# Conditioned transformer layer: two SwiGLU blocks around retention and window attention

A Trainium2 kernel in Tile, and a series of changes to it. Each change is traced through the code, then its result is given.

The kernel runs one layer on 256 tokens of width 2048: a SwiGLU block, a mixing block with retention and sliding-window attention, a second SwiGLU block and a final norm; the three blocks are modulated by rows of `modc` that are computed from `c` and `w_ada`. Most float32 products are split into high and low F32R parts, and `products` adds three partial matmuls per block into PSUM banks of 512 columns. The first 16 gate and up chunks of the first SwiGLU block are built in four groups of input blocks (`bounds` 0, 2, 6, 12, 16), with partial sums kept in `part_of(n)` between groups and the last two chunks of a group kept in their banks. `conditioning` is a generator that `tick` advances beside the matmuls. Tile orders the engines by data and slots, SP runs in program order, and some sections hold TensorE, VectorE and ScalarE to program order too.

## The inputs

The reference program's inputs, by name, type and shape:

~~~text
x: float32 [1, 256, 2048]
c: float32 [1, 2048]
w_ada: float32 [1, 2048, 18432]
b_ada: float32 [1, 18432]
norm_ffn1: float32 [1, 2048]
w_ffn1_gu: float32 [1, 2048, 11264]
w_ffn1_down: float32 [1, 5632, 2048]
norm_mix: float32 [1, 2048]
w_in: float32 [1, 2048, 13312]
w_ret_branch: float32 [1, 2048, 2048]
w_swa_branch: float32 [1, 2048, 2048]
w_out: float32 [1, 2048, 2048]
sinks: float32 [1, 32]
norm_ffn2: float32 [1, 2048]
w_ffn2_gu: float32 [1, 2048, 11264]
w_ffn2_down: float32 [1, 5632, 2048]
norm_final: float32 [2048]
~~~

## The kernel

This version passes the check below. Parts that the changes do not touch are left out, as marked.

~~~python
from contextlib import ExitStack
import numpy as np
import concourse.bass as bass
import concourse.tile as tile
from concourse import mybir
from concourse._compat import with_exitstack
F32 = mybir.dt.float32
F32R = mybir.dt.float32r
U16 = mybir.dt.uint16
AF = mybir.ActivationFunctionType
ALU = mybir.AluOpType
AX = mybir.AxisListType
PSUM = bass.MemoryType.PSUM
P = 128
S = 256
D = 2048
DFF = 5632
NT = S // P
KD = D // P
KF = DFF // P
CH = 512
KB = 4
EPS = 1e-6
RAWS = 4
EARLY = 8
RH, RDK, RDV = 8, 128, 256
QH, KVH, HD = 32, 8, 64
O_RQ, O_RK, O_RV, O_RG = 0, 1024, 2048, 4096
O_SQ, O_SK, O_SV, O_GR, O_GS = 6144, 8192, 8704, 9216, 11264
C_ID = 0
C_COS = C_ID + P
C_SIN = C_COS + NT * 64
C_MASK = C_SIN + NT * 64
C_DEC = C_MASK + 3 * P
C_END = C_DEC + RH * 2 * P
def constants():
    f = np.float32
    half = RDK // 2
    inv = f(1.0) / (f(10000.0) ** (np.arange(half, dtype=f) / f(half)))
    ang = (np.arange(S, dtype=f)[:, None] * inv[None, :]).astype(f)
    cos = np.cos(ang.astype(np.float64)).astype(f).reshape(NT, P, half)
    sin = np.sin(ang.astype(np.float64)).astype(f).reshape(NT, P, half)
    i = np.arange(P)
    causal = np.where(i[None, :] <= i[:, None], 0.0, -1e30).astype(f)
    before = np.where(i[None, :] > i[:, None], 0.0, -1e30).astype(f)
    lg = np.log(1.0 - 2.0 ** (-5.0 - np.arange(RH, dtype=np.float64)))
    dq = i[None, :] - i[:, None]
    dec = np.zeros((P, RH, 2, P))
    for h in range(RH):
        dec[:, h, 0] = np.where(dq >= 0, np.exp(lg[h] * np.maximum(dq, 0)), 0.0)
        dec[:, h, 1] = np.exp(lg[h] * (dq + P))
    dec *= RDK**-0.5
    return np.ascontiguousarray(
        np.concatenate(
            [
                np.eye(P),
                cos.transpose(1, 0, 2).reshape(P, -1),
                sin.transpose(1, 0, 2).reshape(P, -1),
                causal,
                before,
                causal,
                dec.reshape(P, -1),
            ],
            axis=1,
        ).astype(f)
    )
@with_exitstack
def layer_kernel(
    ctx: ExitStack,
    tc: tile.TileContext,
    x,
    c,
    w_ada,
    b_ada,
    norm_ffn1,
    w_ffn1_gu,
    w_ffn1_down,
    norm_mix,
    w_in,
    w_ret_branch,
    w_swa_branch,
    w_out,
    sinks,
    norm_ffn2,
    w_ffn2_gu,
    w_ffn2_down,
    norm_final,
    consts,
    out,
):
    nc = tc.nc
    ctx.enter_context(tc.manual_schedule(engines={mybir.EngineType.SP}))
    b_ada = b_ada[0]
    one = ctx.enter_context(tc.tile_pool(name="one", bufs=1))
    raws = ctx.enter_context(tc.tile_pool(name="raws", bufs=RAWS))
    wsp = ctx.enter_context(tc.tile_pool(name="wsp", bufs=3))
    asp = ctx.enter_context(tc.tile_pool(name="asp", bufs=2))
    slots = ctx.enter_context(tc.tile_pool(name="slots", bufs=4))
    tmp = ctx.enter_context(tc.tile_pool(name="tmp", bufs=5))
    flat = ctx.enter_context(tc.tile_pool(name="flat", bufs=3))
    back = ctx.enter_context(tc.tile_pool(name="back", bufs=4))
    two = ctx.enter_context(tc.tile_pool(name="two", bufs=2))
    psa = ctx.enter_context(tc.tile_pool(name="psa", bufs=4, space=PSUM))
    psm = ctx.enter_context(tc.tile_pool(name="psm", bufs=2, space=PSUM))
    psd = ctx.enter_context(tc.tile_pool(name="psd", bufs=2, space=PSUM))
    HALF = -0.5
    uid = [0]
    def nm(s):
        uid[0] += 1
        return f"{s}_{uid[0]}"
    def acc_bank():
        return psa.tile([P, CH], F32, tag="acc", name=nm("pa"))
    def bank():
        return psm.tile([P, CH], F32, tag="ps", name=nm("ps"))
    def side_bank():
        return psd.tile([P, CH], F32, tag="pd", name=nm("pd"))
    def t512():
        return tmp.tile([P, CH], F32, tag="t512", name=nm("t"))
    def a512():
        return t512()
    def slot():
        return slots.tile([P, KD * S], F32, tag="slot", name=nm("slot"))
    def small(n, tag):
        return two.tile([P, n], F32, tag=tag, name=nm(tag))
    small_c = one.tile([P, C_DEC], F32, tag="small_c", name="small_c")
    ident = small_c[:, C_ID : C_ID + P]
    c_row = one.tile([P, D], F32, tag="row", name="c_row")[0:1, :]
    nc.sync.dma_start(c_row, c)
    b_rows = b_ada.rearrange("(k p) -> k p", p=P)
    rows = t512()
    def small_loads():
        nc.scalar.dma_start(ident, consts[:, C_ID : C_ID + P])
        nc.scalar.dma_start(rows[:, P : 2 * P], b_rows[:P])
        nc.scalar.dma_start(rows[:KD, :P], norm_ffn1[0].rearrange("(k p) -> k p", p=P))
        for i, src in enumerate((norm_mix, norm_ffn2)):
            nc.gpsimd.dma_start(
                rows[i * KD : (i + 1) * KD, 3 * P :], src[0].rearrange("(k p) -> k p", p=P)
            )
        nc.gpsimd.dma_start(rows[: 9 * KD - P, 2 * P : 3 * P], b_rows[P:])
    x_sb = one.tile([P, NT, D], F32, tag="x", name="x_sb")
    eps = one.tile([P, 1], F32, tag="eps", name="eps")
    nc.vector.memset(eps, EPS)
    ones = t512()[0:1, :P]
    nc.vector.memset(ones, 1.0)
    sink_b = one.tile([P, QH], F32, tag="sink", name="sink_b")
    cact = one.tile([P, D], F32, tag="cact", name="cact")
    def spread(j):
        pt = acc_bank()
        nc.tensor.matmul(pt, ones, c_row[:, j * CH : (j + 1) * CH], start=True, stop=True)
        nc.scalar.activation(cact[:, j * CH : (j + 1) * CH], pt, AF.Silu)
    gains = one.tile([P, 3, KD], F32, tag="gains", name="gains")
    bcols = one.tile([P, 9, KD], F32, tag="bcols", name="bcols")
    all_b = bcols.rearrange("p m k -> p (m k)")
    def columns_first():
        pt = bank()
        nc.tensor.transpose(pt[:, :KD], rows[:KD, :P], ident[:KD, :KD])
        nc.tensor.transpose(pt[:, P : 2 * P], rows[:, P : 2 * P], ident)
        nc.scalar.mul(gains[:, 0, :], pt[:, :KD], HALF)
        nc.scalar.copy(all_b[:, :P], pt[:, P : 2 * P])
    def columns_rest():
        pt = bank()
        n, at = 2 * KD, 9 * KD - P
        with tc.issue_after(newest[-1]):
            nc.tensor.transpose(pt[:, :n], rows[:n, 3 * P :], ident[:n, :n])
            nc.tensor.transpose(
                pt[:, P : P + at], rows[:at, 2 * P : 3 * P], ident[:at, :at]
            )
        nc.vector.tensor_copy(gains[:, 1:, :].rearrange("p g k -> p (g k)"), pt[:, :n])
        nc.vector.tensor_copy(all_b[:, P:], pt[:, P : P + at])
        for m in (4, 7):
            nc.vector.tensor_scalar_add(bcols[:, m, :], bcols[:, m, :], 1.0)
    modc = one.tile([P, 9, KD], F32, tag="modc", name="modc")
    AQ = 4
    def ada_load(m, k, w, loads=1):
        src = w_ada[(m * KD + k) * P : (m * KD + k + 1) * P, :]
        for i in range(loads):
            at = slice(i * D // loads, (i + 1) * D // loads)
            nc.sync.dma_start(w[:, at], src[:, at])
# ... lines 179 to 190 left out
    def ada_sums():
        return two.tile([P, KD, AQ], F32, tag="sums", name=nm("sums"))
    def ada_end(m, ks, sums, i=None, passes=AQ):
        dest = modc[:, m, ks]
        if passes > 1:
            nc.vector.tensor_reduce(
                out=dest, in_=sums[:, ks, :passes], axis=AX.X, op=ALU.add
            )
            nc.vector.tensor_add(dest, dest, bcols[:, m, ks])
        else:
            nc.vector.tensor_add(dest, sums[:, ks, 0], bcols[:, m, ks])
        if i is not None:
            nc.vector.tensor_mul(dest, dest, gains[:, i, ks])
    def raw_row():
        raw = raws.tile([P, KB, CH], F32, tag="raw", name=nm("raw"))
        return raw.rearrange("p k n -> p (k n)")
    def two_rows(both=None):
        both = slot() if both is None else both
        turn = [both[:, :D], both[:, D:]]
        def place():
            turn.append(turn.pop(0))
            return turn[-1]
        return place
    def conditioning(outputs, place, behind):
        tiles = [(m, k) for m, _, _ in outputs for k in range(KD)]
        held = {}
        step = 0
        for m, gain, row in outputs:
            sums = ada_sums()
            for k in range(KD):
                for q in range(AQ):
                    for i in range(step // AQ, min((step + pace["ahead"]) // AQ + 1, len(tiles))):
                        if i not in held:
                            held[i] = place()
                            ada_load(*tiles[i], held[i])
                    if behind is not None and step < 2 * AQ:
                        with tc.issue_after(behind.ins):
                            ada_pass(k, held[step // AQ], sums, q)
                    else:
                        ada_pass(k, held[step // AQ], sums, q)
                    step += 1
                    if k == KD - 1 and q == AQ - 1:
                        ada_end(m, slice(0, KD), sums, gain)
                        if row is not None:
                            gate_out(m, row)
                    yield
    def gate_out(m, row):
        ps = bank()
        nc.tensor.transpose(ps[:KD, :P], modc[:, m, :], ident)
        flat = t512()[:KD, :P]
        nc.scalar.mul(flat, ps[:KD, :P], row)
        nc.gpsimd.dma_start(gate_d[m // 3].rearrange("(k p) -> k p", p=P), flat)
    def gate_row():
        return one.tile([P, D], F32, tag="row", name=nm("row"))
    gate_d = [tc.dram_tile([D], F32, name=f"gate_d{i}") for i in range(3)]
    def gate_load(row, m):
        return nc.gpsimd.dma_start(row, gate_d[m // 3][None, :].broadcast_to([P, D]))
    pace = {"steps": iter(()), "rate": 0.0, "due": 0.0, "behind": None}
    def set_pace(outputs, halves, place, ahead):
        assert next(pace["steps"], None) is None
        pace["steps"] = conditioning(outputs, place, pace["behind"])
        pace["rate"] = len(outputs) * KD * AQ / halves
        pace["due"] = 0.0
        pace["ahead"] = ahead
    def tick():
        pace["due"] += pace["rate"]
        while pace["due"] >= 1.0:
            pace["due"] -= 1.0
            next(pace["steps"], None)
    turns = []
    def turn_step():
        for one_turn in list(turns):
            if next(one_turn, turns) is turns:
                turns.remove(one_turn)
    def soon(one_turn):
        next(one_turn)
        turns.append(one_turn)
    side = []
    def step():
        while side:
            try:
                next(side[0])
                break
            except StopIteration:
                side.pop(0)
    def load(w, kb, c0):
        raw = raws.tile([P, KB, CH], F32, tag="raw", name=nm("raw"))
        nc.sync.dma_start(raw, w[c0 // CH, :, kb * KB : (kb + 1) * KB, :])
        return raw
    def products(banks, ah, al, wh, wl, starts, ends, halves=range(NT)):
        n = ah.shape[1]
        parts = ((ah, wh), (al, wh), (ah, wl))
        for i, (act, weights) in enumerate(parts):
            for j in range(n):
                for t in halves:
                    product = nc.tensor.matmul(
                        banks[t],
                        act[:, j, t * P : (t + 1) * P],
                        weights[:, j, :],
                        start=starts and i == 0 and j == 0,
                        stop=ends and i == 2 and j == n - 1,
                    )
        newest.append(product.ins)
        del newest[:-1]
    def split(pool, tag, src, n, hi_engine="act"):
        k = src.shape[1]
        hi = pool.tile([P, 2, n], F32R, tag=tag + "h", name=nm(tag + "h"))[:, :k, :]
        lo = pool.tile([P, 2, n], F32R, tag=tag + "l", name=nm(tag + "l"))[:, :k, :]
        cast.append(nc.scalar.copy(hi, src).ins)
        del cast[:-1]
        low.append(nc.vector.tensor_sub(lo, src, hi.bitcast(F32)).ins)
        del low[:-1]
        return hi, lo
    cast, low, newest = [], [], []
    def pair_tile():
        return asp.tile([P, 2, CH], F32, tag="a", name=nm("a"))
    class Held:
        def __init__(self):
            self.hi = one.tile([P, KD, S], F32R, tag="hh", name=nm("hh"))
            self.lo = one.tile([P, KD, S], F32R, tag="hl", name=nm("hl"))
        def pair(self, k2):
            return self.hi[:, 2 * k2 : 2 * k2 + 2, :], self.lo[:, 2 * k2 : 2 * k2 + 2, :]
    class Whole:
        def __init__(self, tiles):
            self.tiles = tiles
        def pair(self, k2, home=None):
            t = self.tiles[k2 * 2 // KD]
            j = (2 * k2) % KD
            v = t.rearrange("p (k s) -> p k s", s=S)[:, j : j + 2, :]
            if home is None:
                both = pair_tile()
                home = [both[:, i].bitcast(F32R) for i in range(2)]
            hi, lo = (one_half.rearrange("p (k s) -> p k s", k=2) for one_half in home)
            nc.scalar.copy(hi, v)
            nc.vector.tensor_sub(lo, v, hi.bitcast(F32))
            return hi, lo
    class Kept(Whole):
        def __init__(self, tiles, home):
            super().__init__(tiles)
            self.home = home.rearrange("p i (h n) -> p (i h) n", h=2)
            self.made = {}
        def pair(self, k2, home=None):
            if k2 < 4:
                return super().pair(k2, home)
            if k2 not in self.made:
                both = self.home[:, k2 - 4, :].rearrange("p (i n) -> p i n", i=2)
                self.made[k2] = super().pair(k2, [both[:, i] for i in range(2)])
            return self.made[k2]
    def gemm_part(act, w, col0s, banks, kb, KT, ahead=None, close=None):
        pairs = [act.pair(kb * 2 + h) for h in range(2)]
        for i, c0 in enumerate(col0s):
            raw = None if ahead else load(w, kb, c0)
            for h in range(2):
                if ahead:
                    wh, wl = ahead[h]
                else:
                    wh, wl = split(wsp, "w", raw[:, 2 * h : 2 * h + 2, :], CH)
                ah, al = pairs[h]
                ends = kb * KB + 2 * h + 2 == KT or (i == close and h == 1)
                products(banks[i], ah, al, wh, wl, kb + h == 0, ends)
                tick()
            turn_step()
    def gemm(act, w, col0s, KT=KD, ahead=None):
        banks = [[acc_bank() for _ in range(NT)] for _ in col0s]
        for kb in range(KT // KB):
            gemm_part(act, w, col0s, banks, kb, KT, None if kb else ahead)
            step()
        return banks
    def home_tile():
        return slots.tile([P, 2, KD * P], F32R, tag="slot", name=nm("home"))
    def views_of(home):
        return [home[:, i].rearrange("p (k n) -> p k n", n=CH) for i in range(2)]
    def home_views():
        return views_of(home_tile())
    def at_first_use(make):
        made = []
        def get():
            if not made:
                made.append(make())
            return made[0]
        return get
# ... lines 372 to 382 left out
    def weight_by_parts(w, kb, c0, home=None):
        raw = load(w, kb, c0)
        made = {}
        def high(h):
            if home is None:
                made[h] = [
                    wsp.tile([P, 2, CH], F32R, tag=tag, name=nm(tag)) for tag in ("wh", "wl")
# ... lines 390 to 394 left out
        def low(h):
            hi, lo = made[h]
            pace["behind"] = nc.vector.tensor_sub(
                lo, raw[:, 2 * h : 2 * h + 2, :], hi.bitcast(F32)
            )
        return high, low, made
    def transpose_to(dest, src_of, n, ps=None):
        ps = ps or bank()
        for j in range(n):
            nc.tensor.transpose(ps[:, j * P : (j + 1) * P], src_of(j), ident)
        nc.any.tensor_copy(dest, ps[:, : n * P])
    def words(t):
        return t.bitcast(U16).rearrange("p (n i) -> p n i", i=2)
    def turn_by_dma(dest, src, pool=flat, tag="flat"):
        held = {}
        def apart():
            planes = pool.tile([P, CH], F32, tag=tag, name=nm("flat"))
            planes = planes.bitcast(U16).rearrange("p (i n) -> p i n", i=2)
            with tc.issue_after(cast[-1]):
                for i in range(2):
                    nc.scalar.copy(planes[:, i, :], words(src)[:, :, i])
            held["planes"] = planes
        def turn():
            turned = back.tile([P, 2, KB, P], U16, tag="back", name=nm("back"))
            nc.sync.dma_start_transpose(
                turned.rearrange("p i k n -> p (i k) n"),
                held["planes"].rearrange("p i n -> p (i n)"),
            )
            held["turned"] = turned
        into = dest.bitcast(U16).rearrange("p k (s i) -> p k s i", i=2)
        def together():
            with tc.issue_after(cast[-1]):
                for i in range(2):
                    nc.scalar.copy(into[:, :, :, i], held["turned"][:, i])
# ... lines 429 to 441 left out
    def flat_tile():
        return flat.tile([P, CH], F32, tag="flat", name=nm("flat"))
    def square_sum(dest, src, unread=side_bank):
        nc.scalar.activation(unread(), src, AF.Square, accum_out=dest)
    def root_table():
        nc.scalar.activation(small(1, "root"), eps, AF.Abs_reciprocal_sqrt)
# ... lines 448 to 456 left out
    class Root:
        def __init__(self, ssq, t):
            self.base = mean_of_three(ssq, t)
            self.last = ssq[:, t * 4 + 3 : t * 4 + 4]
            self.r, self.v, self.q = (small(1, tag) for tag in ("rs1", "var", "rq1"))
        def root(self):
            nc.scalar.activation(
                self.r, self.last, AF.Abs_reciprocal_sqrt, bias=self.base, scale=1.0 / D
            )
        def mean(self):
            nc.vector.tensor_scalar(
                out=self.v, in0=self.last, scalar1=1.0 / D, scalar2=self.base,
                op0=ALU.mult, op1=ALU.add,
            )
        def near(self):
            nc.vector.scalar_tensor_tensor(
                out=self.q, in0=self.v, scalar=self.r, in1=self.r, op0=ALU.mult, op1=ALU.mult
            )
        def nearer(self):
            nc.vector.scalar_tensor_tensor(
                out=self.r, in0=self.q, scalar=-3.0, in1=self.r, op0=ALU.add, op1=ALU.mult
            )
        def all(self):
            for piece in (self.root, self.mean, self.near, self.nearer):
                piece()
            return self.r
    def modulated(h, k, src, m_shift):
        nc.scalar.activation(
            h, src, AF.Identity,
            bias=modc[:, m_shift, k : k + 1], scale=modc[:, m_shift + 1, k : k + 1],
        )
    def parts_of_h(held, k, h):
        h = h.rearrange("p (k s) -> p k s", s=S)
        nc.scalar.copy(held.hi[:, k : k + 2, :], h)
        nc.vector.tensor_sub(held.lo[:, k : k + 2, :], h, held.hi[:, k : k + 2, :].bitcast(F32))
    def add_gated(bank, t, c0, gate, ssq):
        y = t512()
        xs = x_sb[:, t, c0 : c0 + CH]
        nc.vector.tensor_mul(y, bank, gate[:, c0 : c0 + CH])
        nc.vector.tensor_add(xs, xs, y)
        if ssq is None:
            return
        ci = c0 // CH
        square_sum(ssq[:, t * 4 + ci : t * 4 + ci + 1], xs)
    def later(work, then=None, quick=False):
        (a0, t0, m0), (a1, t1, m1) = work
        order = [a0, a1, None, None, None, t0, t1, None, m0]
# ... lines 504 to 530 left out
    def later_at_once(work):
        for which, steps in enumerate((4, 1, 0)):
            for parts in work:
                parts[which]()
            for _ in range(steps):
                yield
    def swiglu_up(banks_g, banks_u, tiles, ci, parts=None, by_dma=False):
        k0 = ci * KB
        dest = tiles[k0 // KD].rearrange("p (k s) -> p k s", s=S)
# ... lines 540 to 558 left out
        if work:
            turns.append(later(work))
    def ffn_up(held, w, tiles, first, bg=None, turned=(), ahead=None):
        for ci in range(first, DFF // CH):
            bg = bg or gemm(held, w, [ci * CH])[0]
            bu = gemm(held, w, [DFF + ci * CH], ahead=ahead)[0]
            swiglu_up(bg, bu, tiles, ci, by_dma=ci in turned)
            bg = ahead = None
    ORDERED = {mybir.EngineType.PE, mybir.EngineType.DVE, mybir.EngineType.Activation}
    def spare_of(held):
        return [
            t[:, KD // 2 :, :].rearrange("p (k a) s -> p k (a s)", a=2)
            for t in (held.hi, held.lo)
        ]
    def down_product(act, w, gate, KT, spare, before, after, parted=False):
# ... lines 574 to 587 left out
        with tc.manual_schedule(engines=ORDERED):
# ... lines 589 to 593 left out
            def place(kb, h):
# ... lines 595 to 601 left out
                return [back.tile([P, CH], F32R, tag="back", name=nm("back")) for _ in range(2)]
# ... lines 603 to 615 left out
            steps = [step for kb in (a - 2, a, a - 1, b) for step in late[kb]]
            def last(t, which, to=None, cs=slice(0, CH)):
                to = banks[1] if to is None else to
                for kb, h, (wh, wl) in which:
# ... lines 620 to 655 left out
            def gated(t):
                y[t] = t512()
                nc.vector.tensor_mul(y[t], banks[1][t], gate[:, c0 : c0 + CH])
            def added(t):
                xs = x_sb[:, t, c0 : c0 + CH]
                nc.vector.tensor_add(xs, xs, y[t])
            def squared(t):
                square_sum(
                    ssq[:, t * 4 + 3 : t * 4 + 4], x_sb[:, t, c0 : c0 + CH], flat_tile
                )
# ... lines 666 to 670 left out
    ORDER = """
# ... lines 672 to 679 left out
    ON_ACT = (2, 3, 3, 3, 2, 3, 3, 3)
# ... lines 681 to 685 left out
        def before():
            wt = weight(w, 0, c0, home_views())
            for h in range(2):
                parts[0, h] = wt(h)
# ... lines 690 to 696 left out
            def norm(t, kb):
                xn[t, kb] = flat_tile()
                xs = x_sb[:, t, kb * CH : (kb + 1) * CH]
                nc.vector.tensor_scalar(
                    out=xn[t, kb], in0=xs, scalar1=roots[t].r, scalar2=HALF,
                    op0=ALU.mult, op1=ALU.mult,
                )
            def turn(t, kb):
                ps[t, kb] = bank(), side_bank()
                for j in range(KB):
                    js = slice(j * P, (j + 1) * P)
                    to = ps[t, kb][j >= ON_ACT[t * 4 + kb]]
                    nc.tensor.transpose(to[:, js], xn[t, kb][:, js], ident)
# ... lines 710 to 729 left out
            def of_held(t, kb):
                ks, ts = slice(kb * KB, (kb + 1) * KB), slice(t * P, (t + 1) * P)
                h4 = hs[t, kb].rearrange("p (k s) -> p k s", s=P)
                return h4, held.hi[:, ks, ts], held.lo[:, ks, ts]
            def high(t, kb):
                h4, hi, _ = of_held(t, kb)
                nc.scalar.copy(hi, h4)
            def low(t, kb):
                h4, hi, lo = of_held(t, kb)
                nc.vector.tensor_sub(lo, h4, hi.bitcast(F32))
            def head(t, kb, h):
                if not banks:
                    banks.extend(acc_bank() for _ in range(NT))
                k2 = kb * 2 + h
                products(
                    banks, *held.pair(k2), *parts[kb, h], k2 == 0, 2 * k2 + 2 == KD, [t]
                )
# ... lines 747 to 768 left out
    tiles = [slot(), part[0]]
    ring = [tiles[0][:, :D], tiles[0][:, D:]]
    beside = [pair_tile() for _ in range(2)]
    behind = [[back.tile([P, CH], F32, tag="back", name=nm("back")) for _ in range(NT)] for _ in range(2)]
    def part_of(n):
        if n < 2:
            return behind[n]
        if n >= 14:
            return [beside[n - 14][:, t, :] for t in range(NT)]
        at = ((n - 2) % 4) * NT * CH
        return [part[(n - 2) // 4][:, at + t * CH : at + (t + 1) * CH] for t in range(NT)]
    early = [ada_sums() for _ in range(2)]
    rows_of = {}
    def place(m, k):
        if k < 1:
            rows_of[m, k] = raw_row()
        else:
            ring.append(ring.pop(0))
            rows_of[m, k] = ring[-1]
        ada_load(m, k, rows_of[m, k], 2 if k < 2 else 1)
    firsts = (2 * EARLY - 1, 2 * EARLY - 2)
    def first_tile(i, k):
        n = firsts[i]
        c0 = (n % 2) * DFF + (n // 2) * CH
        at = 2 * i + k
        nc.sync.dma_start(first_raw[:, at, :], gu[c0 // CH, :, k, :])
    for t in range(NT):
        nc.sync.dma_start(x_sb[:, t, :], x[0, t * P : (t + 1) * P, :])
    small_loads()
    place(1, 0)
    place(0, 0)
    first_raw = raws.tile([P, KB, CH], F32, tag="raw", name=nm("raw"))
# ... lines 801 to 808 left out
    def square(t, ci, on_act):
        dest = ssq[:, t * 4 + ci : t * 4 + ci + 1]
        xs = x_sb[:, t, ci * CH : (ci + 1) * CH]
        if on_act:
            square_sum(dest, xs, flat_tile)
            return
        nc.vector.tensor_tensor_reduce(
            out=flat_tile(), in0=xs, in1=xs, scale=1.0, scalar=0.0,
            op0=ALU.mult, op1=ALU.add, accum_out=dest,
        )
    def turned_x(k0):
        xn = [t512()[:, : 2 * P] for _ in range(NT)]
        for t in range(NT):
            nc.scalar.mul(xn[t], x_sb[:, t, k0 * P : (k0 + 2) * P], r[:, t : t + 1])
        turned = [bank()[:, :S] for _ in range(2)]
        for i in range(2):
            for t in range(NT):
                nc.tensor.transpose(
                    turned[i][:, t * P : (t + 1) * P], xn[t][:, i * P : (i + 1) * P], ident
                )
        return turned
    def group(ks, passes=2):
        for k0 in ks[::2]:
            for k in (k0, k0 + 1):
                for m in (1, 0):
                    if (m, k) not in rows_of:
                        place(m, k)
                    for q in range(passes):
                        ada_pass(k, rows_of[m, k], early[m], q, passes)
                    yield
            for m in (1, 0):
                ada_end(m, slice(k0, k0 + 2), early[m], 0 if m else None, passes)
            h = t512()
            for i, src in enumerate(turned_x(k0)):
                modulated(h[:, i * S : (i + 1) * S], k0 + i, src, 0)
            parts_of_h(held, k0, h)
    banks, moved = {}, set()
    for n, one_bank in zip(firsts, (acc_bank, side_bank)):
        banks[n] = [one_bank() for _ in range(NT)]
    def end_of(m, k):
        dest = modc[:, m, k : k + 1]
        nc.vector.scalar_tensor_tensor(
            out=dest, in0=early[m][:, k, 0:1], scalar=early[m][:, k, 1:2],
            in1=bcols[:, m, k : k + 1], op0=ALU.add, op1=ALU.add,
        )
        if m:
            nc.vector.tensor_mul(dest, dest, gains[:, 0, k : k + 1])
    def whole_products(k, h):
        for i, n in enumerate(firsts):
            for t in range(NT):
                nc.tensor.matmul(
                    banks[n][t], h[:, k * S + t * P : k * S + (t + 1) * P],
                    first_raw[:, 2 * i + k, :], start=k == 0, stop=k == 1,
                )
    with tc.manual_schedule(engines=ORDERED):
        spread(0)
        spread(1)
        square(0, 0, True)
        spread(2)
        for ci in (1, 2, 3):
            square(0, ci, False)
        square(1, 0, True)
        spread(3)
        square(1, 1, True)
        columns_first()
        for ci in (2, 3):
            square(1, ci, False)
        root_table()
        ada_pass(0, rows_of[1, 0], early[1], 0, 2)
        v, q = small(NT, "rvar"), small(NT, "rq2")
        nc.vector.tensor_reduce(
            out=v, in_=ssq.rearrange("p (t c) -> p t c", t=NT), axis=AX.X, op=ALU.add
        )
        nc.vector.tensor_scalar(
            out=v, in0=v, scalar1=1.0 / D, scalar2=EPS, op0=ALU.mult, op1=ALU.add
        )
        nc.scalar.activation(r, v, AF.Abs_reciprocal_sqrt)
# ... lines 886 to 888 left out
        nc.vector.scalar_tensor_tensor(
            out=r, in0=q, scalar=-3.0, in1=r, op0=ALU.add, op1=ALU.mult
        )
        nc.vector.tensor_scalar_add(bcols[:, 1, :], bcols[:, 1, :], 1.0)
        first_x = turned_x(0)
        ada_pass(0, rows_of[0, 0], early[0], 0, 2)
        end_of(1, 0)
        ada_pass(0, rows_of[0, 0], early[0], 1, 2)
        end_of(0, 0)
        h = t512()
        modulated(h[:, :S], 0, first_x[0], 0)
        whole_products(0, h)
        for m in (1, 0):
            for i in range(2):
                ada_pass(1, rows_of[m, 1], early[m], i, 2)
            end_of(m, 1)
        modulated(h[:, S:], 1, first_x[1], 0)
        parts_of_h(held, 0, h)
        whole_products(1, h)
    bounds = (0, 2, 6, 12, 16)
    groups = [range(a, b) for a, b in zip(bounds, bounds[1:])]
    chunks = list(range(2 * EARLY))
    def load_blocks(n, ks):
        raw = raws.tile([P, KB, CH], F32, tag="raw", name=nm("raw"))
        c0 = (n % 2) * DFF + (n // 2) * CH
        nc.sync.dma_start(raw[:, : len(ks), :], gu[c0 // CH, :, ks[0] : ks[-1] + 1, :])
        return raw
    def visit(n, ks, ends, ticks=False):
        starts = n not in banks
        if starts:
            banks[n] = [acc_bank() for _ in range(NT)]
        raw_of = [(load_blocks(n, part), part) for part in (ks[:KB], ks[KB:]) if part]
        pieces = [
            (raw[:, a : a + 2, :], part[a : a + 2])
            for raw, part in raw_of
            for a in range(0, len(part), 2)
        ]
        for raw, part in pieces:
            a, b = part[0] - ks[0], part[-1] + 1 - ks[0]
            hl = slice(part[0], part[-1] + 1)
            wh, wl = split(wsp, "w", raw[:, : len(part), :], CH)
            products(
                banks[n],
                held.hi[:, hl, :],
                held.lo[:, hl, :],
                wh,
                wl,
                starts and a == 0,
                b == len(ks) and ends,
            )
            if ticks:
                tick()
    def to_parts(n):
        for p, b in zip(part_of(n), banks.pop(n)):
            if n in moved:
                nc.vector.tensor_add(p, p, b)
            else:
                with tc.issue_after(cast[-1]):
                    nc.scalar.copy(p, b)
        moved.add(n)
    ROWS_FFN1 = [(2, None, 0.5), (4, 1, None), (3, None, None)]
    row_ring = []
    def place_row():
        return row_ring[0]() if row_ring else raw_row()
    for g, ks in enumerate(groups):
        final = g == len(groups) - 1
        if final:
            set_pace(ROWS_FFN1, 32 * 192 // 32, place_row, 1)
        order = chunks if (len(groups) - g) % 2 else chunks[::-1]
        coming = iter(()) if final else group(groups[g + 1], 1 if g == 0 else 2)
        due = 0 if final else 2 * len(groups[g + 1])
        stay = () if final else order[-2:]
        for i, n in enumerate(order):
            if g == 0 and n in firsts:
                continue
            visit(n, ks, n not in stay, final)
            if final:
                turn_step()
            last = len(order) - 2
            if g == 0:
                by = [min(due, -(-j * due // 12)) for j in (i - 2, i - 1)]
                by = by[1] - by[0]
            else:
                by = (i + 1) * due // last - i * due // last if i < last else i == last
            for _ in range(by + (g == 0 and i == last)):
                next(coming, None)
            if g == 0:
                for m in {2: firsts[:1], 3: (order[2], firsts[1])}.get(i, order[i - 1 : i]):
                    if m not in stay:
                        to_parts(m)
                if i == 3:
                    columns_rest()
            if n in stay or g == 0:
                continue
            if not final:
                to_parts(n)
            elif n % 2:
                swiglu_up(
                    banks.pop(n - 1),
                    banks.pop(n),
                    tiles,
                    n // 2,
                    (part_of(n - 1), part_of(n)),
                    n // 2 % 2 == 1,
                )
    gate = gate_row()
    tiles.append(slot())
    row_ring.append(two_rows())
    pace["rate"] = (192 - 32) / 117
    pace["ahead"] = AQ
    ffn_up(held, gu, tiles, EARLY, turned=range(EARLY, DFF // CH))
    gate_in = gate_load(gate, 2)
    wi = w_in[0]
    held, head, ahead, *calls = into_norm(3, wi, O_SK, O_SV)
    down_product(Whole(tiles), dn, gate, KF, spare_of(held), *calls)
    x_d = tc.dram_tile([NT, P, D], F32, name="x_d")
    for t in range(NT):
        nc.gpsimd.dma_start(x_d[t], x_sb[:, t, :])
    soft = one.tile([P, NT * D], F32, tag="x", name="soft")
    planes_of = one.tile([P, D], F32, tag="row", name="planes_of")
    RATE_SOFT, RATE_AFTER = 0.25, 0.95
    row_ring.clear()
    set_pace([(7, 2, None), (6, None, None), (5, None, 1.0)], 192 / 0.95, place_row, 2)
    def rows_beside():
        for _ in range(7):
            yield
        row_ring.append(two_rows(one.tile([P, 2 * D], F32, tag="x", name="rows_x")))
        pace["ahead"] = AQ
    def in_chunk(c0):
        return gemm(held, wi, [c0])[0]
    with tc.issue_after(gate_in.ins):
        nc.gpsimd.dma_start(small_c[:, C_COS:], consts[:, C_COS:C_DEC])
        nc.gpsimd.dma_start(sink_b, sinks.broadcast_to([P, QH]))
    kvs = slot()
    skt = kvs[:, : KVH * S].rearrange("p (h s) -> p h s", h=KVH)
# ... lines 1024 to 1026 left out
    for t in range(NT):
        for g in range(2):
            kd = t512()
            nc.vector.tensor_copy(
                kd.rearrange("p (h a d) -> p h a d", h=4, a=2),
                b[t][:, g * 256 : (g + 1) * 256]
                .rearrange("p (h d) -> p h d", h=4)[:, :, None, :]
                .broadcast_to([P, 4, 2, HD]),
            )
            work.append(
                turn_by_dma(skt[:, g * 4 : g * 4 + 4, t * P : (t + 1) * P], kd)
            )
    turns.append(later_by_three(work))
    b = gemm(held, wi, [O_SV], ahead=ahead)[0]
    for t in range(NT):
# ... lines 1042 to 1044 left out
    QUADS, HQ = QH // 4, 4
# ... lines 1046 to 1050 left out
    )
    halves = [slice(i * HD, (i + 1) * HD) for i in range(2)]
    asked, dec = set(), []
    def quad_weights(g):
        assert g // 2 in asked
        late = [side_bank() for _ in range(2)]
        early_q = [bank() for _ in range(2)]
        with tc.issue_after(newest[-1]), tc.high_priority(offset=300):
# ... lines 1059 to 1104 left out
    def quad_apart():
        with tc.issue_after(cast[-1]):
            for a in range(2):
                src = logits[:, 2 * a : 2 * a + 2, :].rearrange("p h n -> p (h n)")
                for i in range(2):
                    nc.scalar.copy(planes[:, a, i, :], words(src)[:, :, i])
# ... lines 1111 to 1121 left out
    def quad_together(turned):
        for a in range(2):
            into = turned_p[:, 2 * a : 2 * a + 2].rearrange("p h b q -> p (h b q)")
            with tc.issue_after(low[-1]):
                for i in range(2):
                    nc.vector.tensor_copy(
                        words(into)[:, :, i], turned[a][:, i * 2 * W3 : (i + 1) * 2 * W3]
                    )
# ... lines 1130 to 1144 left out
    def softmax_heads():
        turned = {}
        for at in range(4 * (QUADS + 1) + 2):
# ... lines 1148 to 1156 left out
            if part == 3 and g >= 1:
                quad_together(turned.pop(g - 1))
                if g == QUADS:
                    dec.append(one.tile([P, D], F32, tag="row", name="dec"))
# ... lines 1161 to 1171 left out
        def asking(ci=ci):
            asked.add(ci)
            if ci == 0:
                pace["rate"] = RATE_SOFT
                side.append(softmax_heads())
# ... lines 1177 to 1304 left out
    x_sb = one.tile([P, NT, D], F32, tag="x", name="x_sb")
# ... lines 1306 to 1315 left out
    gf = one.tile([P, KD * S], F32, tag="hh", name="gf")[:, :D]
    spare = one.tile([P, 2, KD * P], F32R, tag="hl", name="spare")
    nc.gpsimd.dma_start(gf, norm_final[None, :].broadcast_to([P, D]))
    gate_load(gate, 8)
    def final(roots, adding, tail):
        whole, half_done = adding
        for t in range(NT):
            o = [t512() for _ in range(4)]
            def scaled(ci, part=slice(0, CH)):
                cs = slice(ci * CH + part.start, ci * CH + part.stop)
                to = o[ci][:, part]
# ... lines 1327 to 1340 left out
            else:
                first = half_done(0)
                scaled(3, slice(0, CH // 2))
                base = roots[t].base
                nc.vector.scalar_tensor_tensor(
                    out=base, in0=first, scalar=1.0 / D, in1=base, op0=ALU.mult, op1=ALU.add
                )
                half_done(1)
                scaled(3, slice(CH // 2, CH))
            r = roots[t].all()
            for ci in range(4):
                if ci != 1:
                    nc.vector.tensor_scalar(
                        out=o[ci], in0=o[ci], scalar1=r, scalar2=HALF,
                        op0=ALU.mult, op1=ALU.mult,
                    )
                else:
                    nc.scalar.mul(o[ci], o[ci], r)
                queue = nc.scalar if ci % 2 else nc.sync
                queue.dma_start(out[0, t * P : (t + 1) * P, ci * CH : (ci + 1) * CH], o[ci])
    down_product(
        Whole(tiles), w_ffn2_down[0], gate, KF, views_of(spare), lambda: None, final, True
    )
_INS = [
# ... lines 1365 to 1382 left out
_BY_CHUNK = [
    "w_ffn1_gu",
    "w_ffn1_down",
    "w_in",
    "w_ret_branch",
    "w_swa_branch",
    "w_out",
    "w_ffn2_gu",
    "w_ffn2_down",
]
_OUTS = [((1, S, D), "float32")]
def kernel(**inputs):
    import numpy as _np
    import concourse.bacc as _bacc
    import concourse.tile as _tile
    from concourse import mybir as _mybir
    from concourse.bass_utils import run_bass_kernel_spmd as _run
    nc = _bacc.Bacc("TRN2", target_bir_lowering=False, num_devices=1, dynamic_dma_scratch_size=2048)
    arrays, args = {}, []
    given = {n: inputs[n] for n in _INS}
    given["consts"] = constants()
    given["w_ada"] = _np.asarray(given["w_ada"])[0].T
    for name in _BY_CHUNK:
        w = _np.asarray(given[name])
        given[name] = w.reshape(1, w.shape[1] // P, P, w.shape[2] // CH, CH).transpose(
            0, 3, 2, 1, 4
        )
    for name, v in given.items():
        a = _np.ascontiguousarray(v)
        arrays[f"in_{name}_dram"] = a
        args.append(
            nc.dram_tensor(
                f"in_{name}_dram", a.shape, _mybir.dt.from_np(a.dtype), kind="ExternalInput"
            ).ap()
        )
    for i, (shape, dtype) in enumerate(_OUTS):
        dt = _mybir.dt.from_np(_np.dtype(dtype))
        args.append(nc.dram_tensor(f"out_{i}_dram", shape, dt, kind="ExternalOutput").ap())
    with _tile.TileContext(nc, schedule_with_timeline_sim=True) as tc:
        layer_kernel(tc, *args)
    r = _run(nc, [arrays], core_ids=[0])
    got = tuple(r.results[0][f"out_{i}_dram"] for i in range(len(_OUTS)))
    return got[0]
~~~

## The check

Each version is built for the chip and then run in the instruction-level simulator with its race detector on. The run must end, and the outputs must be finite and agree with the reference within bounds. A version can fail by a data race (a PSUM bank conflict among them), a semaphore race, a deadlock, NaN or inf, wrong values, a read of memory that it has not written, or a refusal by the build. The simulator fills memory that was never written with NaN and refuses most reads of bytes that still belong to an earlier tile. Tile gives a tile its slot at its first write; tiles of one tag take their slots in the order in which the code first writes them, while other ready work may be reordered; a deadlock over slots is found when the kernel is built.

## Change 1, to the kernel above

~~~diff
--- before.py
+++ after.py
@@ -86,6 +86,7 @@
     w_ffn2_down,
     norm_final,
     consts,
+    x_t,
     out,
 ):
     nc = tc.nc
@@ -277,7 +278,7 @@
         raw = raws.tile([P, KB, CH], F32, tag="raw", name=nm("raw"))
         nc.sync.dma_start(raw, w[c0 // CH, :, kb * KB : (kb + 1) * KB, :])
         return raw
-    def products(banks, ah, al, wh, wl, starts, ends, halves=range(NT)):
+    def products(banks, ah, al, wh, wl, starts, ends, halves=range(NT), seeded=False):
         n = ah.shape[1]
         parts = ((ah, wh), (al, wh), (ah, wl))
         for i, (act, weights) in enumerate(parts):
@@ -289,6 +290,7 @@
                         weights[:, j, :],
                         start=starts and i == 0 and j == 0,
                         stop=ends and i == 2 and j == n - 1,
+                        skip_group_check=seeded,
                     )
         newest.append(product.ins)
         del newest[:-1]
@@ -827,8 +829,30 @@
                     turned[i][:, t * P : (t + 1) * P], xn[t][:, i * P : (i + 1) * P], ident
                 )
         return turned
+    TURNED = 6
+    root_row = []
+    def roots_in_rows():
+        root_row.append(one.tile([P, D], F32, tag="row", name="root_row")[:, :S])
+        diag = t512()
+        for t in range(NT):
+            nc.scalar.mul(diag[:, t * P : (t + 1) * P], ident, r[:, t : t + 1])
+        full = flat_tile()[:, :P]
+        nc.gpsimd.memset(full, 1.0)
+        rows_ps = bank()
+        with tc.issue_after(newest[-1]):
+            nc.tensor.matmul(rows_ps[:, :S], full, diag[:, :S], start=True, stop=True)
+        nc.scalar.copy(root_row[0], rows_ps[:, :S])
+    def normed_columns(k0):
+        xt = t512()
+        both = xt.rearrange("p (k s) -> p k s", s=S)
+        nc.sync.dma_start(both, x_t[k0 : k0 + 2].rearrange("k p s -> p k s"))
+        nc.gpsimd.tensor_tensor(
+            out=both, in0=both, in1=root_row[0][:, None, :].broadcast_to([P, 2, S]), op=ALU.mult
+        )
+        return [xt[:, i * S : (i + 1) * S] for i in range(2)]
     def group(ks, passes=2):
         for k0 in ks[::2]:
+            srcs = normed_columns(k0) if k0 >= TURNED else None
             for k in (k0, k0 + 1):
                 for m in (1, 0):
                     if (m, k) not in rows_of:
@@ -839,10 +863,10 @@
             for m in (1, 0):
                 ada_end(m, slice(k0, k0 + 2), early[m], 0 if m else None, passes)
             h = t512()
-            for i, src in enumerate(turned_x(k0)):
+            for i, src in enumerate(srcs or turned_x(k0)):
                 modulated(h[:, i * S : (i + 1) * S], k0 + i, src, 0)
             parts_of_h(held, k0, h)
-    banks, moved = {}, set()
+    banks, moved, unlinted = {}, set(), set()
     for n, one_bank in zip(firsts, (acc_bank, side_bank)):
         banks[n] = [one_bank() for _ in range(NT)]
     def end_of(m, k):
@@ -913,10 +937,18 @@
         c0 = (n % 2) * DFF + (n // 2) * CH
         nc.sync.dma_start(raw[:, : len(ks), :], gu[c0 // CH, :, ks[0] : ks[-1] + 1, :])
         return raw
-    def visit(n, ks, ends, ticks=False):
+    def visit(n, ks, ends, ticks=False, ends_all=False):
         starts = n not in banks
+        seeded = starts and n in moved and not ends_all
         if starts:
             banks[n] = [acc_bank() for _ in range(NT)]
+        if starts:
+            unlinted.discard(n)
+        if seeded:
+            unlinted.add(n)
+            for b, p in zip(banks[n], part_of(n)):
+                with tc.issue_after(cast[-1]):
+                    nc.scalar.copy(b, p)
         raw_of = [(load_blocks(n, part), part) for part in (ks[:KB], ks[KB:]) if part]
         pieces = [
             (raw[:, a : a + 2, :], part[a : a + 2])
@@ -933,18 +965,16 @@
                 held.lo[:, hl, :],
                 wh,
                 wl,
-                starts and a == 0,
+                starts and a == 0 and not seeded,
                 b == len(ks) and ends,
+                seeded=n in unlinted,
             )
             if ticks:
                 tick()
     def to_parts(n):
         for p, b in zip(part_of(n), banks.pop(n)):
-            if n in moved:
-                nc.vector.tensor_add(p, p, b)
-            else:
-                with tc.issue_after(cast[-1]):
-                    nc.scalar.copy(p, b)
+            with tc.issue_after(cast[-1]):
+                nc.scalar.copy(p, b)
         moved.add(n)
     ROWS_FFN1 = [(2, None, 0.5), (4, 1, None), (3, None, None)]
     row_ring = []
@@ -961,7 +991,7 @@
         for i, n in enumerate(order):
             if g == 0 and n in firsts:
                 continue
-            visit(n, ks, n not in stay, final)
+            visit(n, ks, n not in stay, final, final or (g == len(groups) - 2 and n in stay))
             if final:
                 turn_step()
             last = len(order) - 2
@@ -978,6 +1008,8 @@
                         to_parts(m)
                 if i == 3:
                     columns_rest()
+                if i == 5:
+                    roots_in_rows()
             if n in stay or g == 0:
                 continue
             if not final:
@@ -1401,6 +1433,7 @@
     arrays, args = {}, []
     given = {n: inputs[n] for n in _INS}
     given["consts"] = constants()
+    given["x_t"] = _np.asarray(given["x"])[0].T.reshape(KD, P, S)
     given["w_ada"] = _np.asarray(given["w_ada"])[0].T
     for name in _BY_CHUNK:
         w = _np.asarray(given[name])
~~~

The change seeds reopened acc_bank tiles from part_of(n) and accumulates without a start flag, and builds normalised columns from k0 = 6 on out of x_t and root_row instead of transposes. Two things are to be checked: whether every column of each seeded bank already has its has_written bit set, and whether root_row holds the "row" slot from after c_row's last read until normed_columns' last read.

The tag `acc` has 4 slots, and only `acc_bank` makes its tiles. When group 1 begins, `banks[1]` and `banks[0]` fill all four; group 0 opened them with `start=True` and wrote 128 partitions and all 512 columns, so every bit is set. The Trainium skill's page "PSUM — Partial Sum Buffer" states that only TensorE changes these bits. `nc.scalar.copy(b, p)` leaves them set, and the product behind it, ordered because both write `b`, adds to the copied sum. Later products are as wide, so this holds for each seeded bank. A seeded bank contains the old `p`, so the plain copy in `to_parts` loses nothing, and `ends_all` leaves the banks that `swiglu_up` receives unseeded, so no block counts twice.

Pool `one` has a single `row` slot. `c_row` is last read by `spread(3)`, before the groups. `root_row` is first written at group 0, `i == 5`. `normed_columns` first runs in group 1 with `k0 = 6` and last in group 2 with `k0 = 14`. The next tile of the tag, `gate`, is first written by `gate_load(gate, 2)`, after `ffn_up`. The slot is held throughout, and `full` times `diag` puts each token's `r` on every partition.

Verdict: it passes the check.

Result: the version passed the check.

## Change 2, on top of change 1

~~~diff
--- before.py
+++ after.py
@@ -965,9 +965,8 @@
                 held.lo[:, hl, :],
                 wh,
                 wl,
-                starts and a == 0 and not seeded,
+                starts and a == 0,
                 b == len(ks) and ends,
-                seeded=n in unlinted,
             )
             if ticks:
                 tick()
~~~

The change lets the first product of a seeded visit carry the start flag again and stops passing seeded to products. Two things are to be checked: whether the partial sum that nc.scalar.copy(b, p) puts into banks[n] is still part of the bank's sum after the first matmul, and whether to_parts leaves in part_of(n) the sum over every group visited so far.

Chunk 2 is reopened in group 1 with blocks 0 and 1 in `part_of(2)`, and `nc.scalar.copy(b, p)` puts that sum into both banks. The first piece has `a == 0` and `starts` is True, so `products` sets `start` on the matmul with `i == 0` and `j == 0` for each half. The Trainium skill's page "PSUM — Partial Sum Buffer" states that such a matmul clears the bank's written bits and overwrites its output. It covers all 512 columns, so the seed is gone after the first matmul.

`to_parts` is a plain `nc.scalar.copy(p, b)` and replaces what `p` held. For chunks 2 to 13, `p` holds blocks 0 to 1, then only 2 to 5, then only 6 to 11. The final bank adds 12 to 15, so `swiglu_up` lacks blocks 0 to 5. Chunks 14 and 15, reopened in group 1 and carried through group 2, lack blocks 0 and 1. Only chunks 0 and 1 are complete. The gate and up sums of seven of the eight early chunk pairs miss terms, and the output is wrong.

Verdict: it gives wrong values.

Result: the version gave wrong values.

~~~text
output 0 (1, 256, 2048): relative error 8.742e-01 (under 2e-2 is asked for); farthest at (0, 235, 1291): 19.364303588867188 for -61.47105026245117
~~~

## Change 3, to the kernel above

~~~diff
--- before.py
+++ after.py
@@ -277,7 +277,7 @@
         raw = raws.tile([P, KB, CH], F32, tag="raw", name=nm("raw"))
         nc.sync.dma_start(raw, w[c0 // CH, :, kb * KB : (kb + 1) * KB, :])
         return raw
-    def products(banks, ah, al, wh, wl, starts, ends, halves=range(NT)):
+    def products(banks, ah, al, wh, wl, starts, ends, halves=range(NT), seeded=False):
         n = ah.shape[1]
         parts = ((ah, wh), (al, wh), (ah, wl))
         for i, (act, weights) in enumerate(parts):
@@ -289,6 +289,7 @@
                         weights[:, j, :],
                         start=starts and i == 0 and j == 0,
                         stop=ends and i == 2 and j == n - 1,
+                        skip_group_check=seeded,
                     )
         newest.append(product.ins)
         del newest[:-1]
@@ -842,7 +843,7 @@
             for i, src in enumerate(turned_x(k0)):
                 modulated(h[:, i * S : (i + 1) * S], k0 + i, src, 0)
             parts_of_h(held, k0, h)
-    banks, moved = {}, set()
+    banks, moved, unlinted = {}, set(), set()
     for n, one_bank in zip(firsts, (acc_bank, side_bank)):
         banks[n] = [one_bank() for _ in range(NT)]
     def end_of(m, k):
@@ -913,10 +914,18 @@
         c0 = (n % 2) * DFF + (n // 2) * CH
         nc.sync.dma_start(raw[:, : len(ks), :], gu[c0 // CH, :, ks[0] : ks[-1] + 1, :])
         return raw
-    def visit(n, ks, ends, ticks=False):
+    def visit(n, ks, ends, ticks=False, ends_all=False):
         starts = n not in banks
+        seeded = starts and n in moved and not ends_all
         if starts:
             banks[n] = [acc_bank() for _ in range(NT)]
+        if starts:
+            unlinted.discard(n)
+        if seeded:
+            unlinted.add(n)
+            for b, p in zip(banks[n], part_of(n)):
+                with tc.issue_after(cast[-1]):
+                    nc.scalar.copy(b, p)
         raw_of = [(load_blocks(n, part), part) for part in (ks[:KB], ks[KB:]) if part]
         pieces = [
             (raw[:, a : a + 2, :], part[a : a + 2])
@@ -933,18 +942,16 @@
                 held.lo[:, hl, :],
                 wh,
                 wl,
-                starts and a == 0,
+                starts and a == 0 and not seeded,
                 b == len(ks) and ends,
+                seeded=n in unlinted,
             )
             if ticks:
                 tick()
     def to_parts(n):
         for p, b in zip(part_of(n), banks.pop(n)):
-            if n in moved:
-                nc.vector.tensor_add(p, p, b)
-            else:
-                with tc.issue_after(cast[-1]):
-                    nc.scalar.copy(p, b)
+            with tc.issue_after(cast[-1]):
+                nc.scalar.copy(p, b)
         moved.add(n)
     ROWS_FFN1 = [(2, None, 0.5), (4, 1, None), (3, None, None)]
     row_ring = []
@@ -961,7 +968,7 @@
         for i, n in enumerate(order):
             if g == 0 and n in firsts:
                 continue
-            visit(n, ks, n not in stay, final)
+            visit(n, ks, n not in stay, final, final or (g == len(groups) - 2 and n in stay))
             if final:
                 turn_step()
             last = len(order) - 2
~~~

The change copies part_of(n) into a reopened acc_bank, accumulates onto it without a start flag, and makes to_parts a plain copy in place of an add. Two things are to be checked: whether every column of each seeded bank has its has_written bit set before the first product, and whether each chunk, those in stay included, counts part_of(n) exactly once by the end of swiglu_up.

Only `acc_bank` uses the four `acc` slots. As group 1 starts, `banks[1]` and `banks[0]` hold all four, each opened by a `start=True` product over 128 partitions and 512 columns. The Trainium skill's page "PSUM — Partial Sum Buffer" states that ScalarE writes neither set nor clear the bits, so the copy finds every bit set and leaves it set. Seeded products clear nothing, and every later start product of `visit` sets the full width again.

For chunks 2 to 13, `p` holds blocks 0 to 1 after group 0, 0 to 5 after group 1 and 0 to 11 after group 2, since each seeded bank contains the old `p` and the copy replaces it. Chunks 14 and 15 are seeded once in group 1, carried through group 2 and copied with 0 to 11. All these restart unseeded in the final group with 12 to 15. Chunks 0 and 1 move 0 to 5 in group 1; `ends_all` leaves them unseeded in group 2, so their banks hold 6 to 15. `swiglu_up` receives disjoint sums covering all 16 blocks.

Verdict: it passes the check.

Result: the version passed the check.

## Change 4, on top of change 1

~~~diff
--- before.py
+++ after.py
@@ -991,7 +991,7 @@
         for i, n in enumerate(order):
             if g == 0 and n in firsts:
                 continue
-            visit(n, ks, n not in stay, final, final or (g == len(groups) - 2 and n in stay))
+            visit(n, ks, n not in stay, final)
             if final:
                 turn_step()
             last = len(order) - 2
~~~

The change stops passing ends_all to visit, so any reopened chunk in moved is seeded from part_of(n), in the last two groups as well. Two things are to be checked: whether part_of(n) enters the sum that swiglu_up forms exactly once for chunks reopened in the final group, and whether the same holds for chunks in stay whose banks carry over into it.

In the final group chunks 2 to 15 are absent from `banks` and present in `moved`. `ends_all` keeps its default False, so `seeded` is True. Their `part_of(n)` holds blocks 0 to 11, which `nc.scalar.copy(b, p)` puts into the new banks, and the products without a start flag add blocks 12 to 15. The bank is then the complete sum. `swiglu_up` still receives `(part_of(n - 1), part_of(n))` beside the banks, to join them as it did when the banks held blocks 12 to 15 alone. Blocks 0 to 11 enter twice.

Chunks 1 and 0 are `order[-2:]` of group 2. `to_parts` copied their blocks 0 to 5 in group 1, so they are in `moved`, and group 2 seeds their banks with those blocks. The final group finds them in `banks`, so they are not reopened and end with blocks 0 to 15. `swiglu_up` joins `part_of(0)` and `part_of(1)` again, and blocks 0 to 5 count twice. All 16 early chunks hold wrong gate or up sums, so the output is wrong.

Verdict: it gives wrong values.

Result: the version gave wrong values.

~~~text
output 0 (1, 256, 2048): relative error 7.396e-01 (under 2e-2 is asked for); farthest at (0, 153, 372): -36.74539566040039 for 29.443193435668945
~~~

## Change 5, on top of change 1

~~~diff
--- before.py
+++ after.py
@@ -830,24 +830,22 @@
                 )
         return turned
     TURNED = 6
-    root_row = []
+    root_rows = []
     def roots_in_rows():
-        root_row.append(one.tile([P, D], F32, tag="row", name="root_row")[:, :S])
         diag = t512()
         for t in range(NT):
             nc.scalar.mul(diag[:, t * P : (t + 1) * P], ident, r[:, t : t + 1])
         full = flat_tile()[:, :P]
         nc.gpsimd.memset(full, 1.0)
-        rows_ps = bank()
+        root_rows.append(side_bank()[:, :S])
         with tc.issue_after(newest[-1]):
-            nc.tensor.matmul(rows_ps[:, :S], full, diag[:, :S], start=True, stop=True)
-        nc.scalar.copy(root_row[0], rows_ps[:, :S])
+            nc.tensor.matmul(root_rows[0], full, diag[:, :S], start=True, stop=True)
     def normed_columns(k0):
         xt = t512()
         both = xt.rearrange("p (k s) -> p k s", s=S)
         nc.sync.dma_start(both, x_t[k0 : k0 + 2].rearrange("k p s -> p k s"))
-        nc.gpsimd.tensor_tensor(
-            out=both, in0=both, in1=root_row[0][:, None, :].broadcast_to([P, 2, S]), op=ALU.mult
+        nc.vector.tensor_mul(
+            both, both, root_rows[0][:, None, :].broadcast_to([P, 2, S])
         )
         return [xt[:, i * S : (i + 1) * S] for i in range(2)]
     def group(ks, passes=2):
@@ -991,7 +989,7 @@
         for i, n in enumerate(order):
             if g == 0 and n in firsts:
                 continue
-            visit(n, ks, n not in stay, final, final or (g == len(groups) - 2 and n in stay))
+            visit(n, ks, n not in stay, g == len(groups) - 2, final)
             if final:
                 turn_step()
             last = len(order) - 2
@@ -1021,7 +1019,7 @@
                     tiles,
                     n // 2,
                     (part_of(n - 1), part_of(n)),
-                    n // 2 % 2 == 1,
+                    True,
                 )
     gate = gate_row()
     tiles.append(slot())
@@ -1433,8 +1431,8 @@
     arrays, args = {}, []
     given = {n: inputs[n] for n in _INS}
     given["consts"] = constants()
+    given["w_ada"] = _np.asarray(given["w_ada"])[0].T
     given["x_t"] = _np.asarray(given["x"])[0].T.reshape(KD, P, S)
-    given["w_ada"] = _np.asarray(given["w_ada"])[0].T
     for name in _BY_CHUNK:
         w = _np.asarray(given[name])
         given[name] = w.reshape(1, w.shape[1] // P, P, w.shape[2] // CH, CH).transpose(
~~~

The change keeps the root rows in a side_bank read by VectorE, turns every early chunk by DMA, and passes visit ticks in the last group but one and ends_all in the final one. Two things are to be checked: whether swiglu_up counts part_of(n) exactly once for chunks in stay, and whether tick issues every ROWS_FFN1 conditioning step before modc is read.

Chunks 1 and 0 are `stay` in group 2 and have been in `moved` since group 1, with blocks 0 to 5 in `part_of(n)`. `ends_all` is False there, so their reopened banks are seeded and carried into the final group. `swiglu_up` gets those banks and `part_of(n)` again: blocks 0 to 5 count twice. This fault shows only in finished outputs.

`set_pace(ROWS_FFN1, ...)` runs in the final group and opens 3 * 16 * 4 = 192 steps. Group 2 ticks while `pace["rate"]` is 0.0, and the final group no longer ticks, so the 32 steps that `(192 - 32) / 117` takes as done are missing. `ffn_up` ticks 3 * 2 * 8 = 48 times. Even one tick for each of the down product's 4 * 22 two-block pieces makes 136 in all, and 136 * 160 / 117 gives 185 steps. `ada_end` for row 3 stands at step 192. The next `set_pace` pulls one step and replaces the generator. `into_norm(3, ...)` needs `modc[:, 3, :]`, which is unwritten; that read stops the run before outputs are compared.

Verdict: it reads memory that it has not written, or goes out of bounds.

Result: the version read memory that it had not written, or went out of bounds.

~~~text
RuntimeError: Attempt to read data for sbuf tensor modc_106 (id: 16) accessed memory that's uninitialized
~~~

## Change 6, to the kernel above

~~~diff
--- before.py
+++ after.py
@@ -279,19 +279,19 @@
         return raw
     def products(banks, ah, al, wh, wl, starts, ends, halves=range(NT)):
         n = ah.shape[1]
-        parts = ((ah, wh), (al, wh), (ah, wl))
-        for i, (act, weights) in enumerate(parts):
-            for j in range(n):
-                for t in halves:
-                    product = nc.tensor.matmul(
-                        banks[t],
-                        act[:, j, t * P : (t + 1) * P],
-                        weights[:, j, :],
-                        start=starts and i == 0 and j == 0,
-                        stop=ends and i == 2 and j == n - 1,
-                    )
-        newest.append(product.ins)
-        del newest[:-1]
+        for j in range(n):
+            first, last = starts and j == 0, ends and j == n - 1
+            for t in halves:
+                ts = slice(t * P, (t + 1) * P)
+                ps = banks[t]
+                nc.tensor.matmul(ps, ah[:, j, ts], wh[:, j, :], start=first, stop=False)
+                nc.tensor.matmul(ps, al[:, j, ts], wh[:, j, :], start=False, stop=False)
+                newest.append(
+                    nc.tensor.matmul(
+                        ps, ah[:, j, ts], wl[:, j, :], start=False, stop=last
+                    ).ins
+                )
+                del newest[:-1]
     def split(pool, tag, src, n, hi_engine="act"):
         k = src.shape[1]
         hi = pool.tile([P, 2, n], F32R, tag=tag + "h", name=nm(tag + "h"))[:, :k, :]
~~~

The change reorders products so that the three partial products of one block and half are issued together, and records newest after each such triple. Two things are to be checked: whether each bank's start and stop flags fall only on the first and last matmul of its accumulation, and whether wl is available at its earlier use without a circular wait among the ordered engines.

For one bank the new order is, per `j`, `ah` with `wh`, `al` with `wh`, `ah` with `wl`: the same 3 * n matmuls as before. `first` needs `j == 0` and sits on the first of them; `last` needs `j == n - 1` and sits on the third. Each half `t` has its own `[P, CH]` F32 tile, 2 KiB per partition and so one whole bank, and the start for the second half, issued after the first half's triple, clears nothing of the first. The last matmul of the call is still `ah` with `wl` for the last `j` and `t`, so `newest` ends with the same instruction.

`wl` is written by `nc.vector.tensor_sub(lo, src, hi.bitcast(F32))`, which reads the loaded weights and `hi` and no product. Every call of `products` already read all four operands, so each is written before the call in program order. The writer's slot wait concerns matmuls of earlier calls. Every wait among the ordered engines thus points backwards in program order, and reading `wl` as the third operand closes no circle.

Verdict: it passes the check.

Result: the version passed the check.

## Change 7, on top of change 1

~~~diff
--- before.py
+++ after.py
@@ -991,7 +991,7 @@
         for i, n in enumerate(order):
             if g == 0 and n in firsts:
                 continue
-            visit(n, ks, n not in stay, final, final or (g == len(groups) - 2 and n in stay))
+            visit(n, ks, n not in stay, g == len(groups) - 2, final)
             if final:
                 turn_step()
             last = len(order) - 2
~~~

The change alters the last two arguments of visit, so ticks is set in the last group but one and ends_all only in the final group. Two things are to be checked: whether chunks in stay, reopened in the last group but one, have part_of(n) counted exactly once by swiglu_up, and whether tick issues every ROWS_FFN1 step before its modc columns are read.

`order` of group 2 ends with chunks 1 and 0. They entered `moved` in group 1 with blocks 0 to 5, and `ends_all`, now `final`, is False in group 2. `visit` therefore copies `part_of(n)` into their new banks, which carry into the final group. `swiglu_up` is given the banks and `part_of(n)`, so blocks 0 to 5 enter twice. That needs a finished output to be seen.

The generator for `ROWS_FFN1` is made by `set_pace` at the start of the final group; in group 2 the rate is 0.0 and `tick` issues nothing. The final group's 16 visits with 2 pieces each no longer tick, which removes 32 of 192 steps. The later rate, 160 / 117, needs 141 ticks for all 192. `ffn_up` gives 3 * 2 * 8 = 48, and even a tick for every two-block piece of `w_ffn1_down` adds 4 * 22 = 88: 136 in all. Row 3, last in the list, is written by `ada_end` at step 192, and the following `set_pace` discards the generator after one more step. `into_norm(3, ...)` takes `modc[:, m_shift, k : k + 1]` as shift, and for shift 3 it reads unwritten bytes. The run stops there, before any comparison.

Verdict: it reads memory that it has not written, or goes out of bounds.

Result: the version read memory that it had not written, or went out of bounds.

~~~text
RuntimeError: Attempt to read data for sbuf tensor modc_106 (id: 16) accessed memory that's uninitialized
~~~

## Change 8, on top of change 3

~~~diff
--- before.py
+++ after.py
@@ -968,7 +968,7 @@
         for i, n in enumerate(order):
             if g == 0 and n in firsts:
                 continue
-            visit(n, ks, n not in stay, final, final or (g == len(groups) - 2 and n in stay))
+            visit(n, ks, n not in stay, final, final)
             if final:
                 turn_step()
             last = len(order) - 2
~~~

The change sets ends_all only in the final group, so chunks in stay that reopen in the last group but one are seeded from part_of(n). Two things are to be checked: whether swiglu_up's sum for those chunks contains part_of(n) exactly once, and whether the banks they reopen have has_written set in every column before the first product without a start flag.

In group 1 chunks 0 and 1 are visited in banks carried from group 0, and `to_parts` stores blocks 0 to 5 in `part_of(n)` and adds both to `moved`. Group 2 visits them last, as `stay`. They are absent from `banks`, in `moved`, and `ends_all` is now False, so `seeded` is True and the copy puts blocks 0 to 5 into the new banks. Blocks 6 to 11 are added. The final group finds the banks, adds 12 to 15 and hands them to `swiglu_up` together with `part_of(0)` and `part_of(1)`. Those parts still hold blocks 0 to 5, so these blocks are counted twice, in the gate chunk and in the up chunk of `ci` 0.

The reopened banks are `acc` slots, whose earlier products all wrote 128 partitions and 512 columns. Every bit is set, ScalarE's copy changes none, and the first product without a start flag adds to the seed as intended. The bits are sound; the seed is what is surplus. The first 512 of 5632 hidden columns are wrong for every token, and the down product spreads them over the whole output.

Verdict: it gives wrong values.

Result: the version gave wrong values.

~~~text
output 0 (1, 256, 2048): relative error 5.477e-01 (under 2e-2 is asked for); farthest at (0, 30, 1179): 42.92658233642578 for -14.143402099609375
~~~

## Change 9, on top of change 3

~~~diff
--- before.py
+++ after.py
@@ -950,8 +950,11 @@
                 tick()
     def to_parts(n):
         for p, b in zip(part_of(n), banks.pop(n)):
-            with tc.issue_after(cast[-1]):
-                nc.scalar.copy(p, b)
+            if n in moved:
+                nc.vector.tensor_add(p, p, b)
+            else:
+                with tc.issue_after(cast[-1]):
+                    nc.scalar.copy(p, b)
         moved.add(n)
     ROWS_FFN1 = [(2, None, 0.5), (4, 1, None), (3, None, None)]
     row_ring = []
~~~

The change restores the add in to_parts for chunks already in moved, while visit still seeds reopened banks from part_of(n). Two things are to be checked: whether the bank that to_parts adds to p holds only products not yet in p, and whether part_of(n) holds each group's products exactly once when the next visit or swiglu_up reads it.

Chunk 2 enters `moved` in group 0 with `p` = s0, the sum over blocks 0 and 1. In group 1 `visit` seeds its bank with `nc.scalar.copy(b, p)` and adds blocks 2 to 5, so the bank holds s0 + s1. `to_parts` finds the chunk in `moved` and runs `nc.vector.tensor_add(p, p, b)`. The bank it adds contains `p` already, so it does not hold new products alone.

`p` becomes 2 s0 + s1. Group 2 seeds from that, adds blocks 6 to 11, and the next add leaves 4 s0 + 2 s1 + s2. The final visit is unseeded and brings s3, so for chunks 2 to 13 `swiglu_up` sees blocks 0 and 1 four times and blocks 2 to 5 twice. Chunks 14 and 15, seeded in group 1 and carried through group 2, end with 2 s0 + s1 + s2. Chunks 0 and 1 are moved once, by the copy, and are right. Seven of the eight gate and up pairs enter the activation with wrong sums, and the output carries wrong values.

Verdict: it gives wrong values.

Result: the version gave wrong values.

~~~text
output 0 (1, 256, 2048): relative error 1.009e+00 (under 2e-2 is asked for); farthest at (0, 12, 1291): 52.04527282714844 for -62.85625457763672
~~~
